# A change to a kernel

A Trainium2 kernel in raw Bass. Each change is traced through the code before it is run; then its result is given, and at the end why.

## The inputs

From the reference program:

~~~python
D_MODEL = 1024
BATCH = 1
SEQ = 512
DEPTH = 2
DEC_BATCH = 8
DEC_SEQ = 4
PAST_LEN = 512
PAGE_SIZE = 128
N_MIXERS = 2
N_CONV_LAYERS = (DEPTH + 1) // 2
N_SB_LAYERS = DEPTH // 2
CONV_WIDTH = 31
N_HEADS = 16
HEAD_DIM = D_MODEL // N_HEADS
Q_BLOCK = 128
N_GROUPS = 4
EXPERTS_PER_GROUP = 8
N_EXPERTS = N_GROUPS * EXPERTS_PER_GROUP
TOP_K_FINE = 2
D_EXPERT = D_MODEL // 4
NORM_EPS = 1e-6
LN_EPS = 1e-5
SB_BIAS_INIT = -6.0
kernel_name = "hybrid_conformer_conv_stickbreaking_hmoe_step"
_drawn_inputs = setup_inputs
def setup_inputs(seed: int = 0) -> dict:
    key = jax.random.key(seed)
    ks = jax.random.split(key, 32)
    f32 = jnp.float32
    def nrm(k, shape, scale):
        return jax.random.normal(k, shape, f32) * scale
    n_pages = PAST_LEN // PAGE_SIZE
    n_used = DEC_BATCH * n_pages
    n_pool = n_used + n_used // 4
    perm = jax.random.permutation(ks[5], n_pool)
    page_table = perm[:n_used].reshape(DEC_BATCH, n_pages).astype(jnp.int32)
    D = D_MODEL
    return {
        "x_prompt": nrm(ks[0], (BATCH, SEQ, D), 1.0),
        "x_sample": nrm(ks[1], (DEC_BATCH, DEC_SEQ, D), 1.0),
        "state_conv": nrm(ks[2], (N_CONV_LAYERS, DEC_BATCH, CONV_WIDTH - 1, D), 1.0),
        "cache_k": nrm(ks[3], (N_SB_LAYERS, n_pool, PAGE_SIZE, N_HEADS, HEAD_DIM), 1.0),
        "cache_v": nrm(ks[4], (N_SB_LAYERS, n_pool, PAGE_SIZE, N_HEADS, HEAD_DIM), 1.0),
        "page_table": page_table,
        "norm_mix": 1.0 + nrm(ks[6], (DEPTH, D), 0.05),
        "norm_ffn": 1.0 + nrm(ks[7], (DEPTH, D), 0.05),
        "norm_final": 1.0 + nrm(ks[8], (D,), 0.05),
        "conv_w_pw1": nrm(ks[9], (N_CONV_LAYERS, D, 2 * D), D ** -0.5),
        "conv_b_pw1": nrm(ks[10], (N_CONV_LAYERS, 2 * D), 0.02),
        "conv_w_dw": nrm(ks[11], (N_CONV_LAYERS, CONV_WIDTH, D), CONV_WIDTH ** -0.5),
        "conv_b_dw": nrm(ks[12], (N_CONV_LAYERS, D), 0.02),
        "conv_ln_g": 1.0 + nrm(ks[13], (N_CONV_LAYERS, D), 0.05),
        "conv_ln_b": nrm(ks[14], (N_CONV_LAYERS, D), 0.02),
        "conv_w_pw2": nrm(ks[15], (N_CONV_LAYERS, D, D), D ** -0.5),
        "conv_b_pw2": nrm(ks[16], (N_CONV_LAYERS, D), 0.02),
        "sb_w_qkv": nrm(ks[17], (N_SB_LAYERS, D, 3 * D), D ** -0.5),
        "sb_w_o": nrm(ks[18], (N_SB_LAYERS, D, D), D ** -0.5),
        "sb_logit_bias": SB_BIAS_INIT + nrm(ks[26], (N_SB_LAYERS, N_HEADS), 0.1),
        "moe_w_coarse": nrm(ks[19], (DEPTH, D, N_GROUPS), D ** -0.5),
        "moe_b_coarse": nrm(ks[20], (DEPTH, N_GROUPS), 0.01),
        "moe_w_fine": nrm(ks[21], (DEPTH, N_GROUPS, D, EXPERTS_PER_GROUP), D ** -0.5),
        "moe_b_fine": nrm(ks[22], (DEPTH, N_GROUPS, EXPERTS_PER_GROUP), 0.01),
        "moe_w_gate": nrm(ks[23], (DEPTH, N_EXPERTS, D, D_EXPERT), D ** -0.5),
        "moe_w_up": nrm(ks[24], (DEPTH, N_EXPERTS, D, D_EXPERT), D ** -0.5),
        "moe_w_down": nrm(ks[25], (DEPTH, N_EXPERTS, D_EXPERT, D), D_EXPERT ** -0.5),
    }
def setup_inputs(seed=0):
    import zlib
    import numpy as np
    out = dict(_drawn_inputs(seed))
    spreads = {}
    factors = {'sb_logit_bias': 31.688,
     'moe_b_coarse': 4.832,
     'moe_b_fine': 3.698,
     'cache_k': 8.0,
     'cache_v': 8.0,
     'sb_w_o': 8.0}
    for name, (base, spread) in spreads.items():
        noise = np.random.default_rng([zlib.crc32(name.encode()), seed]).standard_normal(out[name].shape)
        drawn = base * np.exp(spread * noise) if base else spread * noise
        out[name] = __import__('jax').numpy.asarray(drawn.astype(out[name].dtype))
    for name, factor in factors.items():
        out[name] = (out[name] * factor).astype(out[name].dtype)
    return out
~~~

## The kernel

This version passes the check below. Parts that the changes do not touch are left out, as marked.

~~~python
import concourse.bass as bass
from concourse import mybir
import numpy as np
from contextlib import ExitStack
F32 = mybir.dt.float32
BF16 = mybir.dt.bfloat16
I32 = mybir.dt.int32
U32 = mybir.dt.uint32
ALU = mybir.AluOpType
ACT = mybir.ActivationFunctionType
AX = mybir.AxisListType
P = 128
D = 1024
KT = D // P
SEQ = 512
DB, DS = 8, 4
NS = DB * DS
TOK = SEQ + NS
NB = SEQ // P + 1
ROWS = [P] * (SEQ // P) + [NS]
HALF = TOK // 2
W = 31
TAPS_PE, TAPS_LAST = 7, 14
DIAGS = TAPS_LAST
HIST = W - 1
STREAM = HIST + SEQ + DB * (HIST + DS)
SAMPLE0 = HIST + SEQ
NH, DH = 16, 64
PAST, PAGE = 512, 128
NPG = PAST // PAGE
NG, EPG = 4, 8
NE = NG * EPG
NR = 8 + NE
FE = D // 4
CAP = 64
OVERS = -(-TOK // CAP) - 1
RIN, RDN, EARLY = 6, 7, 5
FAR = 1.0e6
IDLE = 4096.0
NORM_EPS, LN_EPS = 1e-6, 1e-5
NEG = -1.0e30
SOFT = 30.0
V_DW, V_MIX, V_FFN, V_B1, V_BDW, V_LNG, V_LNB, NV = 0, 31, 33, 35, 37, 38, 39, 40
A_HN = 0
A_HT = A_HN + NB * D
A_XS = A_HT + KT * TOK + 32
FG = 2 * KT * FE
FD = FE * D // P
A_FFN = 5120
A_IN = 6080
A_DOWN = A_IN + RIN * FG
A_LG = A_DOWN + RDN * FD
A_END = A_LG + NB * NR
A_W2 = A_LG - KT * D
class Chain:
    def __init__(self, eng, sem):
        self.eng, self.sem, self.n = eng, sem, 0
    def __call__(self, ins):
        self.n += 1
        ins.then_inc(self.sem, 1)
        self.eng.wait_ge(self.sem, self.n)
class LoopChain:
    def __init__(self, eng, sem, it, per):
        self.eng, self.sem, self.it, self.per, self.n = eng, sem, it, per, 0
    def __call__(self, ins):
        self.n += 1
        assert self.n <= self.per
        ins.then_inc(self.sem, 1)
        self.eng.wait_ge(self.sem, self.it * self.per + self.n)
class Kernel:
    def __init__(self, nc, ctx, dram):
# ... lines 72 to 75 left out
        self.arena = self.sb("arena", [P, A_END])
        self.ident = self.sb("ident", [P, P])
        self.before = self.sb("before", [P, P])
# ... lines 79 to 82 left out
        self.iota = self.sb("iota", [P, NE])
        self.gtab = self.sb("gtab", [P, NE // 2])
# ... lines 85 to 98 left out
        self.feed = [None, None]
        self.psum = ctx.enter_context(nc.psum_tensor("psum", [P, 8 * 512], F32))
        self.ps = [self.psum[:, 512 * i:512 * i + 512] for i in range(8)]
        self.hn_dram = nc.dram_tensor("rows_in", [TOK, D], F32, kind="Internal").ap()
        self.y_dram = nc.dram_tensor("rows_out", [2 * TOK, D], F32, kind="Internal").ap()
# ... lines 104 to 107 left out
        return self.sems[-1]
    def settle(self, eng):
        eng.sem_inc(self.settled, 1)
    def recycle(self):
        self.nc.clear_and_free_semaphores(self.sems)
        self.nc.all_engine_barrier()
        self.sems = []
    def region(self, at, *dims):
        n = 1
        for x in dims:
            n *= x
        assert at + n <= A_END
        v = self.arena[:, at:at + n]
        if len(dims) == 1:
            return v
        names = "abcd"[:len(dims)]
        return v.rearrange(f"p ({' '.join(names)}) -> p {' '.join(names)}", **dict(zip(names[1:], dims[1:])))
    def HN(self):
        return self.region(A_HN, NB, D)
    def HT(self):
        return self.region(A_HT, KT, TOK)
class Feed:
    def __init__(self, K, layer):
        self.K, self.layer = K, layer
        self.s_in = [K.sem(f"ffn{layer}_win{u}") for u in range(RIN)]
        self.s_down = [K.sem(f"ffn{layer}_wdown{u}") for u in range(RDN)]
        self.s_rows = K.sem(f"ffn{layer}_rows_in")
    def into(self, sp, e):
        load_expert_in(self.K, sp, self.layer, e, (e + 1) % RIN, self.s_in[(e + 1) % RIN])
    def down(self, sp, e):
        load_expert_down(self.K, sp, self.layer, e, (e + 1) % RDN, self.s_down[(e + 1) % RDN])
    def early(self, sp):
        for e in range(EARLY):
            self.into(sp, e)
        for e in range(2 * self.layer):
            self.down(sp, e)
    def late(self, sp, router):
        if self.layer == 1:
            self.into(sp, EARLY)
        for e in range(2 * self.layer, RDN - 1):
            self.down(sp, e)
        sp.wait_ge(router.s["sums"], NB)
    def rest(self, sp):
        if self.layer == 0:
            self.into(sp, EARLY)
        self.down(sp, RDN - 1)
    def landed_in(self, eng, e):
        eng.wait_ge(self.s_in[(e + 1) % RIN], 32 * (e // RIN + 1))
    def landed_down(self, eng, e):
        eng.wait_ge(self.s_down[(e + 1) % RDN], 16 * (e // RDN + 1))
ORDER = (0, 1, NB - 1, 2, 3)
LAST = NB - 1
class RouterRows:
    def __init__(self, K, layer, added, added_s, at):
        self.K, self.layer, self.added, self.added_s = K, layer, added, added_s
        self.s = {n: K.sem(f"router{layer}_{n}") for n in ("square", "root", "rs", "hn", "turned", "xt", "xtb", "sums", "lg", "zero")}
        self.XT = [K.region(at + D * v, KT, P) for v in range(2)]
        self.t_ps = K.psum[:, 0:2 * 512].rearrange("p (k t) -> p k t", t=P)
        self.l_ps = K.ps[3][:, 0:NB * NR].rearrange("p (b r) -> p b r", b=NB)
    def whole(self, eng, i):
        b = ORDER[i]
        if b == NB - 1:
            eng.wait_ge(self.added_s, 1)
        else:
            eng.wait_ge(self.added, 2 * b + 2)
    def act_scaled(self, act, i):
        K, s, b = self.K, self.s, ORDER[i]
        r, HN, a = ROWS[ORDER[i]], self.K.HN(), self.K.nc.scalar
        self.whole(act, i)
        a.activation(HN[0:r, b, :], K.X[0:r, b, :], ACT.Square, accum_out=K.ss[0:r, b:b + 1]).then_inc(s["square"], 1)
        act.wait_ge(s["square"], i + 1)
        a.activation(K.rstd[0:r, b:b + 1], K.ss[0:r, b:b + 1], ACT.Sqrt, bias=K.eps[0:r, :], scale=1.0 / D).then_inc(s["root"], 1)
        act.wait_ge(s["rs"], i + 1)
        a.activation(HN[0:r, b, :], K.X[0:r, b, :], ACT.Copy, scale=K.rstd[0:r, b:b + 1]).then_inc(s["hn"], 1)
        act.wait_ge(s["hn"], i + 1)
        act.dma_start(K.hn_dram[P * b:P * b + r], HN[0:r, b, :]).then_inc(K.feed[self.layer].s_rows, 16)
    def act_turned(self, act, i):
        r = ROWS[ORDER[i]]
        act.wait_ge(self.s["turned"], i + 1)
        if i >= 2:
            act.wait_ge(self.s["sums"], i - 1)
        if i < LAST:
            self.K.nc.scalar.activation(self.XT[i % 2][:, :, 0:r], self.t_ps[:, :, 0:r], ACT.Copy).then_inc(self.s["xt"], 1)
        else:
            self.K.nc.scalar.activation(self.XT[i % 2][:, 0:4, :], self.t_ps[:, 0:4, :], ACT.Copy).then_inc(self.s["xt"], 1)
    def pe_turned(self, pe, i, k0, k1):
        K, b = self.K, ORDER[i]
# ... lines 195 to 204 left out
    def pe_sums(self, pe, i):
        K, b = self.K, ORDER[i]
# ... lines 207 to 210 left out
        for k in range(KT):
            if i == LAST and k == 4:
                pe.wait_ge(self.s["xtb"], 1)
            last = K.nc.tensor.matmul(self.l_ps[0:r, b, :], self.XT[i % 2][:, k, 0:r], K.wr[:, self.layer, k, :], start=(k == 0), stop=(k == KT - 1))
# ... lines 215 to 219 left out
        K, b = self.K, ORDER[i]
# ... lines 221 to 223 left out
    def dve_logits(self, dve, i):
        K, b = self.K, ORDER[i]
# ... lines 226 to 230 left out
        K.nc.vector.scalar_tensor_tensor(out=K.lg[0:r, b, :], in0=self.l_ps[0:r, b, :], scalar=K.rstd[0:r, b:b + 1],
                                         in1=K.br[0:r, self.layer, :], op0=ALU.mult, op1=ALU.add).then_inc(self.s["lg"], 1)
# ... lines 233 to 294 left out
    K.QT, K.KTr = K.region(at, KT, TOK), K.region(at + KT * TOK, KT, TOK)
    K.VN = K.HN()
    at += 2 * KT * TOK
    K.a0 = at
    K.kv_early = at + KT * TOK + NB * D + 4 * KT * P
    K.kv_late = at
    K.keys_in = [K.kv_early, K.kv_early + NPG * D]
    K.values_in = [K.kv_late, K.kv_late + NPG * D]
    K.s_qw = [K.nc.alloc_semaphore(name=f"qkv_w{u}") for u in range(4)]
def attention_layout(K):
    K.s_keys = [K.sem(f"pages_keys{v}") for v in range(2)]
    K.s_values = [K.sem(f"pages_values{v}") for v in range(2)]
    K.ptab = K.sb("ptab", [1, DB * NPG], I32)
    K.sbb = K.sb("sbb", [P, NH])
    K.s_small = K.sem("attn_small")
# ... lines 310 to 316 left out
def stage_qkv(K):
# ... lines 318 to 326 left out
    def chunk_landed(eng, i):
        eng.wait_ge(qkv_chunk_sem(K, i), 16 if i < 2 else 16 * (i // 2))
    def chunk_used(eng, i):
        if 4 <= i < 8:
            eng.wait_ge(s["step"], NB * (i - 3))
        else:
            eng.wait_ge(s["p1"], 2 * (i + 1) if i < 4 else 2 * (i - 3))
# ... lines 334 to 337 left out
    with nc.Block() as block:
# ... lines 339 to 431 left out
        def tile_out(eng, q, t, n, copy):
            eng.wait_ge(s["p1" if n else "p0"], KT * q + t + 1)
            copy((K.KTr, K.QT)[q][:, t, n * HALF:(n + 1) * HALF], K.ps[tile_bank(q, t) + n][:, 0:HALF]).then_inc(s["v" if n else "a"], 1)
        def step_out(eng, t, copy, sem):
            c, b = divmod(t, NB)
            eng.wait_ge(s["step"], t + 1)
# ... lines 438 to 443 left out
        def rows_out(eng, g, copy, sem):
            b, h = divmod(g, 2)
            eng.wait_ge(s["turned"], g + 1)
            copy(KN[0:ROWS[b], b, h * 512:(h + 1) * 512], K.ps[6 + h][0:ROWS[b], :]).then_inc(sem, 1)
        @block.scalar
        def _(act):
            a = nc.scalar
            plain = lambda o, i: a.activation(o, i, ACT.Copy)
# ... lines 452 to 459 left out
            for t in range(KT):
                tile_out(act, 1, t, 0, lambda o, i: a.activation(o, i, ACT.Copy, scale=DH ** -0.5))
# ... lines 462 to 474 left out
def stage_sample_attention(K):
# ... lines 476 to 482 left out
    PAIRS = DB // 2
# ... lines 484 to 490 left out
    def rows(*dims, r=P):
# ... lines 492 to 498 left out
    lo, sp_, A = rows(NK), rows(NK), rows(NK)
    AT = rows(NPG + 1, P)
    qb = [rows(2, KT, GW) for _ in range(2)]
    neg, m01 = rows(PAIRS, NS), rows(PAIRS, NS)
    maskT = rows(DB, R, r=NS)
    Om = rows(NH // 2, DH)
    own, sel = rows(NH // 2), rows(2, 2, DS)
    hot_h, bcol = rows(NH), rows(1)
# ... lines 507 to 524 left out
    with nc.Block() as block:
# ... lines 526 to 623 left out
        def keys_out(eng, copy, on_act, p, first, last):
            for m in range(first, last):
                i = NCH * p + m
                if by_act(i) == on_act:
                    u, k = divmod(m, KT)
                    if p > 0:
                        eng.wait_ge(s["z"], p)
                    eng.wait_ge(s["t"], i + 1)
                    copy(KS[u][:, k, :], K.ps[TB[i % 3]][:]).then_inc(s["ka" if on_act else "kd"], 1)
        @block.scalar
        def _(act):
            a = nc.scalar
            a.preload_act_table_set("natural_log_exp_and_others")
            def keys(p, first, last):
                keys_out(act, lambda o, i: a.activation(o, i, ACT.Copy), True, p, first, last)
            keys(0, 0, NCH)
            for p in range(PAIRS):
# ... lines 641 to 654 left out
                a.activation(AT[:, 0:NPG, :], K.ps[7].rearrange("p (g r) -> p g r", r=P), ACT.Copy)
                a.activation(AT[0:NS, NPG, :], ATn, ACT.Copy).then_inc(s["at"], 1)
# ... lines 657 to 744 left out
    K.wo = K.region(A_W2, KT, D)
    K.s_wo = K.sem("wo")
# ... lines 747 to 884 left out
                below(diag2(t), 2)
                return below(Y(t)[:, 1, HQ:YW], 1)
            def diagonal_x(t):
                return below(t[:, 0:P], 1)
            for e in range(NH):
                pool.wait_ge(s["my"], e + 1)
                diagonals_y(sp_[e % 2]).then_inc(s["smy"], 1)
                if e >= 1:
                    pool.wait_ge(s["eay"], e)
                    diagonals_y(A[(e - 1) % 3]).then_inc(s["amy"], 1)
                    pool.wait_ge(s["eax"], e)
                    diagonal_x(A[(e - 1) % 3]).then_inc(s["amx"], 1)
                pool.wait_ge(s["mx"], e + 1)
                diagonal_x(sp_[e % 2]).then_inc(s["smx"], 1)
            pool.wait_ge(s["eay"], NH)
            diagonals_y(A[(NH - 1) % 3]).then_inc(s["amy"], 1)
            pool.wait_ge(s["eax"], NH)
            diagonal_x(A[(NH - 1) % 3]).then_inc(s["amx"], 1)
def stage_project(K):
    nc = K.nc
    s = {n: K.sem(f"wo_{n}") for n in ("y", "ys", "added", "added_s")}
    K.feed[1] = Feed(K, 1)
    OT, GW = K.HT(), P // 4
    rows = RouterRows(K, 1, s["added"], s["added_s"], A_IN + 6 * FG)
    with nc.Block() as block:
        @block.sync
        def _(sp):
            K.feed[1].early(sp)
            sp.wait_ge(s["y"], 8)
            sp.wait_ge(s["ys"], 1)
            K.feed[1].late(sp, rows)
        @block.gpsimd
        def _(pool):
            nc.gpsimd.memset(K.lg[:, NB - 1, :], 0.0).then_inc(rows.s["zero"], 1)
        @block.tensor
        def _(pe):
            def y(b, n, k0, k1):
                i = 2 * b + n
                if k0 == 0 and i >= 4:
                    pe.wait_ge(s["added"], i - 3)
                for k in range(k0, k1):
                    last = nc.tensor.matmul(K.ps[4 + i % 4][:], OT[:, k, b * P:(b + 1) * P], K.wo[:, k, n * 512:(n + 1) * 512],
                                            start=(k == 0), stop=(k == KT - 1))
                if k1 == KT:
                    last.then_inc(s["y"], 1)
            def ys():
                for k in range(KT):
                    for j in range(4):
                        last = nc.tensor.matmul(K.ps[2][GW * j:GW * (j + 1), 0:2 * P], OT[:, k, SEQ:TOK], K.wo[:, k, 2 * P * j:2 * P * (j + 1)],
                                                start=(k == 0), stop=(k == KT - 1))
                last.then_inc(s["ys"], 1)
            rows.pe_program(pe, y, ys)
        @block.scalar
        def _(act):
            nc.scalar.preload_act_table_set("sqrt_and_others")
            rows.act_program(act)
        @block.vector
        def _(dve):
            def add(b, n):
                i = 2 * b + n
                dve.wait_ge(s["y"], i + 1)
                x = K.X[:, b, n * 512:(n + 1) * 512]
# ... lines 947 to 953 left out
            rows.dve_program(dve, add, add_s)
def conv_places(K):
    K.c_w = [K.region(19600 + u * 2 * KT * P, KT, 2, P) for u in range(3)]
    K.c_hist = K.region(25744, 2, D)
    K.w2 = K.region(A_W2, KT, D)
    K.s_cw = [K.sem(f"conv_w{u}") for u in range(3)]
    K.s_hist, K.s_w2, K.s_b2 = K.sem("conv_hist"), K.sem("conv_w_pw2"), K.sem("conv_b_pw2")
    K.b2 = K.region(27792, D)
    K.s_br = K.sem("setup_br")
# ... lines 963 to 966 left out
def stage_conv(K):
# ... lines 968 to 973 left out
    K.feed[0] = Feed(K, 0)
    names = ("projg", "proj", "histT", "histout", "sig", "glu", "diag", "ptap", "zero", "tap", "halves", "sprod", "sred", "sample", "c", "sq",
             "stat", "st", "var", "root", "rows", "spread", "centred", "scaled", "act", "y", "ys", "added", "added_s", "bias", "turned", "tail", "wr")
# ... lines 977 to 989 left out
    rows, low, place = K.region(A_W2, D), K.region(A_W2 + D, 2), K.region(A_W2 + D + 2, 2, NB, 2)
# ... lines 991 to 1012 left out
    router = RouterRows(K, 0, s["added"], s["added_s"], A_IN + 2 * D)
    with nc.Block() as block:
        @block.sync
        def _(sp):
# ... lines 1017 to 1022 left out
            sp.dma_start(K.c_hist[0:DB // 2 * HIST], d["state_conv"][0].rearrange("(a s) t c -> (s t) a c", a=2)).then_inc(K.s_hist, 16)
            load_conv_weights(K, sp, 1)
            sp.dma_start(K.b2, d["conv_b_pw2"].partition_broadcast(P)).then_inc(K.s_b2, 16)
            load_conv_weights(K, sp, 2)
            sp.dma_start(K.dealt[:], d["norm_ffn"].rearrange("a (p k) -> p a k", k=KT)).then_inc(K.s_br, 16)
            sp.dma_start(d["conv_state_s"][0, :, 0:HIST - DS, :], d["state_conv"][0, :, DS:HIST, :]).then_inc(s_st, 16)
            for i in range(2):
                sp.dma_start(K.wr[:, i, :, 0:NG], d["moe_w_coarse"][i].rearrange("(k p) g -> p k g", p=P)).then_inc(K.s_br, 16)
                for g in range(NG):
                    sp.dma_start(K.wr[:, i, :, 8 + EPG * g:8 + EPG * (g + 1)],
                                 d["moe_w_fine"][i, g].rearrange("(k p) e -> p k e", p=P)).then_inc(K.s_br, 16)
                sp.dma_start(K.br[:, i, 0:NG], d["moe_b_coarse"][i:i + 1, :].partition_broadcast(P)).then_inc(K.s_br, 16)
                sp.dma_start(K.br[:, i, 8:NR], d["moe_b_fine"][i:i + 1].rearrange("a g e -> a (g e)").partition_broadcast(P)).then_inc(K.s_br, 16)
            for ct in range(3, KT):
                sp.wait_ge(s["proj"], ct - 2)
                load_conv_weights(K, sp, ct)
            sp.dma_start(K.w2, d["conv_w_pw2"][0].rearrange("(k p) c -> p k c", p=P)).then_inc(K.s_w2, 16)
            sp.wait_ge(s_st, 16)
            sp.wait_ge(K.s_br, 16 * (2 * (NG + 3) + 1))
            sp.wait_ge(s["tail"], 4)
            sp.dma_start(d["conv_state_p"][0, 0], tail[0:HIST, 0, :]).then_inc(s_out, 16)
            for q in range(DB):
                sp.dma_start(d["conv_state_s"][0, q, HIST - DS:HIST, :], tail[DS * q:DS * (q + 1), 1, :]).then_inc(s_out, 16)
            sp.wait_ge(s["ptap"], KT)
            sp.wait_ge(s["sample"], KT)
            sp.wait_ge(s["halves"], KT)
            sp.wait_ge(s["bias"], 1)
            K.feed[0].early(sp)
            sp.wait_ge(s_out, 16 * (1 + DB))
            sp.wait_ge(s["y"], 8)
            sp.wait_ge(s["ys"], 1)
            K.feed[0].late(sp, router)
        @block.gpsimd
        def _(pool):
            chain = Chain(pool, s_pool)
            nc.gpsimd.memset(K.ident[:], 0.0)
            nc.gpsimd.memset(K.before[:], 0.0)
            nc.gpsimd.memset(K.negtri[:], 0.0)
            nc.gpsimd.memset(K.ones[:], 1.0)
            nc.gpsimd.memset(K.negones[:], -1.0)
            nc.gpsimd.memset(K.wr[:, :, :, NG:8], 0.0)
            nc.gpsimd.memset(K.br[:, :, NG:8], NEG)
            chain(nc.gpsimd.memset(K.ones16[:], 1.0))
            nc.gpsimd.affine_select(out=K.ident[:], in_=K.ident[:], compare_op=ALU.not_equal, fill=1.0, base=0,
                                    pattern=[[-1, P]], channel_multiplier=1).then_inc(s_c, 1)
            nc.gpsimd.affine_select(out=K.before[:], in_=K.before[:], compare_op=ALU.is_ge, fill=1.0, base=0,
                                    pattern=[[-1, P]], channel_multiplier=1)
            nc.gpsimd.affine_select(out=K.negtri[:], in_=K.negtri[:], compare_op=ALU.is_gt, fill=-1.0, base=0,
                                    pattern=[[1, P]], channel_multiplier=-1)
            nc.gpsimd.iota(K.iota[:], pattern=[[1, NE]], base=0, channel_multiplier=0, allow_small_or_imprecise_dtypes=True)
            nc.gpsimd.iota(K.count[0][:], pattern=[[32, 4], [1, 8], [8, 4]], base=0, channel_multiplier=0, allow_small_or_imprecise_dtypes=True)
            nc.gpsimd.iota(K.count[1][:], pattern=[[32, 4], [-1, 8], [8, 4]], base=7, channel_multiplier=0, allow_small_or_imprecise_dtypes=True)
            nc.gpsimd.iota(K.gtab[:], pattern=[[P, NE // 2]], base=0, channel_multiplier=0, allow_small_or_imprecise_dtypes=True)
            nc.gpsimd.iota(low[:, 0:1], pattern=[[0, 1]], base=0, channel_multiplier=1, allow_small_or_imprecise_dtypes=True)
            nc.gpsimd.iota(place[:, 0], pattern=[[P, NB], [0, 2]], base=-int(IDLE), channel_multiplier=1, allow_small_or_imprecise_dtypes=True)
            nc.gpsimd.iota(place[:, 1], pattern=[[P, NB], [TOK, 2]], base=-int(IDLE), channel_multiplier=1, allow_small_or_imprecise_dtypes=True).then_inc(s_place, 1)
            nc.gpsimd.memset(K.lg[:, NB - 1, :], 0.0).then_inc(router.s["zero"], 1)
            nc.gpsimd.memset(U[:, :, 0:HIST], 0.0).then_inc(s["zero"], 1)
            pool.wait_ge(K.s_b2, 16)
            pool.wait_ge(n0["out"], NB)
            for b, r in enumerate(ROWS):
                last = nc.gpsimd.tensor_tensor(K.X[0:r, b, :], K.X[0:r, b, :], K.b2[0:r], ALU.add)
            last.then_inc(s["bias"], 1)
# ... lines 1086 to 1097 left out
        def _(pe):
# ... lines 1099 to 1140 left out
            for k in range(KT):
                last = nc.tensor.transpose(K.ps[4][:, k * NV:(k + 1) * NV], rows[0:NV, k * P:(k + 1) * P], K.ident[0:NV, 0:NV])
# ... lines 1143 to 1167 left out
            pe.wait_ge(s["rows"], 1)
# ... lines 1169 to 1195 left out
            router.pe_program(pe, y, ys)
        @block.scalar
        def _(act):
            a = nc.scalar
            act.dma_start(rows[V_DW:V_DW + W], d["conv_w_dw"][0]).then_inc(s_vec, 16)
            act.dma_start(rows[V_MIX:V_MIX + 2], d["norm_mix"]).then_inc(s_vec, 16)
            act.dma_start(rows[V_FFN:V_FFN + 2], d["norm_ffn"]).then_inc(s_vec, 16)
            act.dma_start(rows[V_B1:V_B1 + 2], d["conv_b_pw1"].rearrange("a (h c) -> (a h) c", h=2)).then_inc(s_vec, 16)
            for r, n in ((V_BDW, "conv_b_dw"), (V_LNG, "conv_ln_g"), (V_LNB, "conv_ln_b")):
                act.dma_start(rows[r:r + 1], d[n]).then_inc(s_vec, 16)
# ... lines 1206 to 1213 left out
            def diagonals(ct):
                if ct >= 2:
                    act.wait_ge(s["ptap"], ct - 1)
                for j in range(ntaps[ct]):
                    last = a.activation(diag[ct % 2][:, j, :], K.ident[:], ACT.Copy, scale=vec[:, ct, V_DW + j:V_DW + j + 1])
# ... lines 1219 to 1237 left out
            for q in range(4):
                r = HIST if q < 2 else NS
                a.activation(tail[0:r, q // 2, q % 2 * 512:(q % 2 + 1) * 512], K.ps[q][0:r, :], ACT.Copy).then_inc(s["tail"], 1)
# ... lines 1241 to 1250 left out
            router.act_program(act)
        @block.vector
        def _(dve):
# ... lines 1254 to 1362 left out
            v.reciprocal(rstd, rstd).then_inc(s["rows"], 1)
# ... lines 1364 to 1383 left out
            router.dve_program(dve, add, add_s)
def in_place(K, u):
    return K.region(A_IN + u * FG, 2, KT, FE)
def down_place(K, u):
    return K.region(A_DOWN + u * FD, FE // P, D)
def load_expert_in(K, sp, layer, e, u, sem):
    into = in_place(K, u)
    for m, name in enumerate(("moe_w_gate", "moe_w_up")):
        sp.dma_start(into[:, m], K.d[name][layer, e].rearrange("(p k) f -> p k f", p=P)).then_inc(sem, 16)
def load_expert_down(K, sp, layer, e, u, sem):
    sp.dma_start(down_place(K, u), K.d["moe_w_down"][layer, e].rearrange("(p j) c -> p j c", p=P)).then_inc(sem, 16)
def stage_ffn(K, layer):
    nc, d = K.nc, K.d
    L = f"ffn{layer}_"
    NJ = FE // P
    PAIRS = NE // 2
    HN, HT = K.HN(), K.HT()
    s = {n: K.sem(L + n) for n in (
        "member", "rank", "exp", "exps", "chain", "clear", "late",
        "oh", "idx", "ix", "xt", "xe", "gu", "silu", "h", "ht", "hT", "y", "ya", "yv")}
    t = {n: K.sem(L + "tail_" + n) for n in ("gain", "added", "added_s", "square", "square_s", "root", "root_s", "rs", "rs_s", "diag", "turned", "out_s", "row", "row_s", "weighted_s", "scaled_s", "stored")}
    o = {n: K.sem(L + "over_" + n) for n in ("oh", "idx", "ix", "gather", "xt", "xe", "gu", "silu", "h", "ht", "hT", "y", "ya", "yv", "store", "sent", "w", "chain")}
    feed = K.feed[layer]
    s_rows = feed.s_rows
    s_gather, s_gather1, s_store = K.sem(f"{L}gather"), K.sem(f"{L}gather_pair1"), K.sem(f"{L}store")
# ... lines 1409 to 1415 left out
    XR, XE, yo = small(D), small(KT, P), small(D)
    gs, h, hT = (small(NJ, P) for _ in range(3))
    OH = small(NB * 2 * P // 2).bitcast(BF16).rearrange("p (c t) -> p c t", t=P)
    t12, posg = small(NB, 2, NE), small(PAIRS, NB * 2)
    assert at[0] <= A_FFN
    at[0] = A_FFN
    lg = K.lg
    cm, fm, f8 = (small(NB, 8) for _ in range(3))
    ci, fi = (small(NB, 8).bitcast(U32) for _ in range(2))
    og = small(NB, NG)
    prod = small(NB, NG, EPG)
    gi, fidx, e12 = small(NB, 1), small(NB, 2), small(NB, 2)
    m12 = small(NB, 2, NE)
    mm16 = small(NB * NE // 2).bitcast(BF16).rearrange("p (b e) -> p b e", e=NE)
    r12, far, near, pos = (small(NB, 2) for _ in range(4))
    ex, esum, gtop, w1, mx = small(NB, NG + 1), small(NB, 1), small(NB, 1), small(NB, 1), small(1)
    cnt = small(NE)
    idx = small(PAIRS + 1, 2).bitcast(I32)
    assert at[0] <= A_IN, at[0]
    ranks = K.ps[4][:, 0:NB * NE].rearrange("p (b r) -> p b r", b=NB)
    counts = K.ps[5][:, 0:NE]
    ix_ps = K.ps[3][:, 0:3]
    xt_ps = K.psum[:, 6 * 512:8 * 512].rearrange("p (k t) -> p k t", t=P)
    mm = nc.tensor.matmul
    reg = lambda eng, ap, hi: eng.value_load(ap, min_val=0, max_val=hi)
    half = (slice(0, CAP), slice(CAP, 2 * CAP))
    flat = lambda t: t.rearrange("p (j t) -> p j t", t=P)
    hflat = h.rearrange("p j f -> p (j f)")
    vgain = K.dealt[:, layer, :].unsqueeze(2).to_broadcast([P, KT, P])
    w_in = lambda e: in_place(K, (e + 1) % RIN)
    w_down = lambda e: down_place(K, (e + 1) % RDN)
    Y = [K.region(A_IN + 5 * FG + 2 * D * b, 2, D) for b in range(4)] + [K.region(A_IN + FG, 2, D)]
    final_gain = K.region(A_IN + 3 * FG, D)
    squares = [K.region(A_HN + D * b, D) for b in range(NB)]
    halves = [K.psum[:, 2048 * i:2048 * i + 2048].rearrange("p (k t) -> p k t", t=2 * P) for i in range(2)]
    small_t = K.ps[7][:, 256:256 + KT * NS].rearrange("p (k t) -> p k t", t=NS)
    mix = V_MIX + 1
    def which_slots(oh):
        for b, r in enumerate(ROWS):
            for j in range(2):
                last = mm(ix_ps, oh[0:r, 2 * b + j, :], K.hl[0:r, b, j, :], start=(b == 0 and j == 0), stop=(b == NB - 1 and j == 1))
        return last
    def rows_turned(xr):
        for k in range(KT):
            last = nc.tensor.transpose(xt_ps[:, k, :], xr[:, k::KT], K.ident[:])
        return last
    def gate_up(out, ws, xe):
        for k in range(KT):
            for q, w in enumerate(ws):
                last = mm(out[half[q], :].rearrange("t (m f) -> t m f", m=2), xe[:, k, half[q]], w[:, :, k, :], start=(k == 0), stop=(k == KT - 1))
        return last
    def hidden_turned():
        for j in range(NJ):
            last = nc.tensor.transpose(K.ps[2][:, j * P:(j + 1) * P], hflat[:, j::NJ], K.ident[:])
        return last
    def down(ws):
        for n in range(2):
            for j in range(NJ):
                for q, w in enumerate(ws):
                    last = mm(K.ps[4 + n][half[q], :], hT[:, j, half[q]], w[:, j, n * 512:(n + 1) * 512], start=(j == 0), stop=(j == NJ - 1))
        return last
    def one_hot(oh, places, table):
        return nc.vector.tensor_tensor(oh, K.count[table][:].unsqueeze(1).to_broadcast([P, 2 * NB, P]), places.unsqueeze(2).to_broadcast([P, 2 * NB, P]), ALU.is_equal)
    def slots_out(g):
        return nc.vector.tensor_scalar(idx[:, g, :], ix_ps[:, 0:2], ix_ps[:, 2:3], IDLE, ALU.add, ALU.add)
    def fetch(xr, g):
        return nc.gpsimd.indirect_dma_start(xr, None, K.hn_dram, bass.IndirectOffsetOnAxis(ap=idx[:, g, 0:1], axis=0), bounds_check=TOK - 1, oob_is_err=False)
    def send(y, g):
        return nc.gpsimd.indirect_dma_start(K.y_dram, bass.IndirectOffsetOnAxis(ap=idx[:, g, 1:2], axis=0), y, None, bounds_check=2 * TOK - 1, oob_is_err=False)
    with nc.Block() as block:
        @block.sync
        def _(sp):
            sp.wait_ge(s_gather, 16)
            feed.rest(sp)
            for n in range(RIN // 2, PAIRS + 1):
                for e in (2 * n, 2 * n + 1):
                    if e < NE:
                        sp.wait_ge(s["gu"], (e - RIN) // 2 + 1)
                        feed.into(sp, e)
                for e in (2 * n - 2, 2 * n - 1):
                    if e >= RDN:
                        sp.wait_ge(s["y"], (e - RDN) // 2 + 1)
                        feed.down(sp, e)
            if layer == 1:
                sp.wait_ge(s["gu"], PAIRS - 2)
                sp.dma_start(final_gain, d["norm_final"].partition_broadcast(P)).then_inc(t["gain"], 16)
            sp.wait_ge(s["late"], 1)
            sp.wait_ge(s["y"], PAIRS)
            flag = reg(sp, K.over[0:1, 0:1], 1)
            with sp.If(flag > 0):
                with sp.Fori(1, 1 + OVERS) as c:
                    with sp.Fori(0, PAIRS) as g:
                        n = PAIRS * c + g - PAIRS
                        sp.wait_ge(o["y"], n + 1)
                        for u in range(2):
                            load_expert_in(K, sp, layer, 2 * g + u, u, o["w"])
                            load_expert_down(K, sp, layer, 2 * g + u, u, o["w"])
                sp.wait_ge(o["sent"], 1 + OVERS * PAIRS)
            sp.wait_ge(s_store, 16 * PAIRS)
            for b in (LAST, 0, 1, 2, 3):
                rows = K.y_dram.rearrange("(j t) c -> t j c", t=TOK)[P * b:P * b + ROWS[b]]
                sp.dma_start(Y[b][0:ROWS[b]], rows).then_inc(s_back[b], 16)
            if layer == 0:
                load_qkv_chunk(K, sp, 0)
                load_qkv_chunk(K, sp, 1)
            else:
                for b in (0, 1, LAST, 2, 3):
                    if b == LAST:
                        sp.wait_ge(t["row_s"], 1)
                        sp.dma_start(d["y_sample"].rearrange("s t c -> (s t) c"), Y[b][0:NS, 0, :]).then_inc(t["stored"], 16)
                    else:
                        sp.wait_ge(t["row"], b + 1)
# ... lines 1528 to 1530 left out
        def _(pe):
# ... lines 1532 to 1544 left out
            def rows_in(g):
# ... lines 1546 to 1551 left out
                rows_turned(yo if g == 1 else XR).then_inc(s["xt"], 1)
            def products(g):
                pe.wait_ge(s["hT"], g + 1)
                if g >= 1:
                    pe.wait_ge(s["ya"], g)
                    pe.wait_ge(s["yv"], g)
                for e in (2 * g, 2 * g + 1):
                    feed.landed_down(pe, e)
                down([w_down(e) for e in (2 * g, 2 * g + 1)]).then_inc(s["y"], 1)
# ... lines 1561 to 1563 left out
            for g in range(PAIRS):
# ... lines 1565 to 1568 left out
                for e in es:
                    feed.landed_in(pe, e)
                gate_up(K.ps[g % 2], [w_in(e) for e in es], XE).then_inc(s["gu"], 1)
# ... lines 1572 to 1580 left out
            pe.wait_ge(s["late"], 1)
            flag = reg(pe, K.over[0:1, 0:1], 1)
            with pe.If(flag > 0):
                pe.wait_ge(s["ya"], PAIRS)
                pe.wait_ge(s["yv"], PAIRS)
                pe.sem_inc(o["y"], 1)
                pe.sem_inc(o["idx"], 1)
                with pe.Fori(0, OVERS * PAIRS) as n:
# ... lines 1589 to 1593 left out
                    rows_turned(XR).then_inc(o["xt"], 1)
# ... lines 1595 to 1597 left out
                    gate_up(K.ps[0], [in_place(K, u) for u in range(2)], XE).then_inc(o["gu"], 1)
# ... lines 1599 to 1603 left out
                    down([down_place(K, u) for u in range(2)]).then_inc(o["y"], 1)
            if layer == 0:
                for i, b in enumerate((0, 1, LAST, 2, 3)):
                    r = ROWS[b]
                    pe.wait_ge(t["diag"], i + 1)
                    if b == 2:
                        pe.wait_ge(t["out_s"], 1)
                    into = small_t if b == LAST else halves[b // 2][:, :, P * (b % 2):P * (b % 2 + 1)]
                    for k in range(KT):
                        last = mm(into[:, k, :], K.X[0:r, b, k * P:(k + 1) * P], K.scaled[i % 2][0:r, 0:r], start=True, stop=True)
                    last.then_inc(t["turned"], 1)
        @block.gpsimd
        def _(pool):
            pool.wait_ge(s_rows, 16 * NB)
            nc.gpsimd.memset(XR, 0.0).then_inc(s["clear"], 1)
            nc.gpsimd.memset(yo, 0.0).then_inc(s["clear"], 1)
            pool.wait_ge(s["clear"], 2)
            def gather(g):
                pool.wait_ge(s["ix"], g + 1)
                if g == 1:
                    fetch(yo, g).then_inc(s_gather1, 16)
                    return
                if g == 2:
                    pool.wait_ge(s["xt"], 1)
                elif g >= 3:
                    pool.wait_ge(s["xt"], g)
                fetch(XR, g).then_inc(s_gather, 16)
            for g in range(3):
                gather(g)
            for g in range(PAIRS):
                if g + 3 < PAIRS:
                    gather(g + 3)
                pool.wait_ge(s["ya"], g + 1)
                pool.wait_ge(s["yv"], g + 1)
                send(yo, g).then_inc(s_store, 16)
            pool.wait_ge(s["late"], 1)
            flag = reg(pool, K.over[0:1, 0:1], 1)
            with pool.If(flag > 0):
                pool.wait_ge(s_store, 16 * PAIRS)
                pool.sem_inc(o["sent"], 1)
                with pool.Fori(0, OVERS * PAIRS) as n:
                    pool.wait_ge(o["ix"], n + 1)
                    K.settle(pool)
                    fetch(XR, PAIRS).then_inc(o["gather"], 16)
                    pool.wait_ge(o["ya"], n + 1)
                    pool.wait_ge(o["yv"], n + 1)
                    K.settle(pool)
                    send(yo, PAIRS).then_inc(o["store"], 16)
                    pool.wait_ge(o["store"], 16 * n + 16)
                    pool.sem_inc(o["sent"], 1)
            x = K.X[0:NS, LAST, :]
            for j in range(2):
                pool.wait_ge(t["weighted_s"], j + 1)
                nc.gpsimd.tensor_tensor(x, Y[LAST][0:NS, j, :], x, ALU.add).then_inc(t["added_s"], 1)
                pool.wait_ge(t["added_s"], j + 1)
            if layer == 1:
                pool.wait_ge(t["scaled_s"], 1)
                pool.wait_ge(t["gain"], 16)
                nc.gpsimd.tensor_tensor(Y[LAST][0:NS, 0, :], Y[LAST][0:NS, 1, :], final_gain[0:NS], ALU.mult).then_inc(t["row_s"], 1)
        @block.scalar
        def _(act):
            a = nc.scalar
            act.wait_ge(s["exp"], 1)
            a.activation(ex, ex, ACT.Exp).then_inc(s["exps"], 1)
            a.preload_act_table_set("silu_and_others")
            def result(g):
                act.wait_ge(s["y"], g + 1)
                if g >= 1:
                    act.wait_ge(s_store, 16 * g)
                a.activation(yo[:, 0:512], K.ps[4][:], ACT.Copy).then_inc(s["ya"], 1)
            for g in range(PAIRS):
                act.wait_ge(s["gu"], g + 1)
                if g >= 1:
                    act.wait_ge(s["h"], g)
                a.activation(gs, flat(K.ps[g % 2][:, 0:FE]), ACT.Silu).then_inc(s["silu"], 1)
                if g >= 1:
                    result(g - 1)
            result(PAIRS - 1)
            act.wait_ge(s["late"], 1)
            flag = reg(act, K.over[0:1, 0:1], 1)
            with act.If(flag > 0):
                with act.Fori(0, OVERS * PAIRS) as n:
                    act.wait_ge(o["gu"], n + 1)
                    K.settle(act)
                    a.activation(gs, flat(K.ps[0][:, 0:FE]), ACT.Silu).then_inc(o["silu"], 1)
                    act.wait_ge(o["y"], n + 2)
                    act.wait_ge(o["sent"], n + 1)
                    K.settle(act)
                    a.activation(yo[:, 0:512], K.ps[4][:], ACT.Copy).then_inc(o["ya"], 1)
            a.preload_act_table_set("sqrt_and_others")
            def squared(b):
                act.wait_ge(t["added"], 2 * b + 2)
                a.activation(squares[b], K.X[:, b, :], ACT.Square, accum_out=K.ss[:, b:b + 1]).then_inc(t["square"], 1)
                act.wait_ge(t["square"], b + 1)
                a.activation(K.rstd[:, b:b + 1], K.ss[:, b:b + 1], ACT.Sqrt, bias=K.eps[:], scale=1.0 / D).then_inc(t["root"], 1)
            def squared_s():
                act.wait_ge(t["added_s"], 2)
                a.activation(squares[LAST][0:NS], K.X[0:NS, LAST, :], ACT.Square, accum_out=K.ss[0:NS, LAST:NB]).then_inc(t["square_s"], 1)
                act.wait_ge(t["square_s"], 1)
                a.activation(K.rstd[0:NS, LAST:NB], K.ss[0:NS, LAST:NB], ACT.Sqrt, bias=K.eps[0:NS], scale=1.0 / D).then_inc(t["root_s"], 1)
            def half_out(i):
                act.wait_ge(t["turned"], 5 if i else 2)
                for k in range(KT // 2):
                    a.activation(HT[:, k, 2 * P * i:2 * P * (i + 1)], halves[i][:, k, :], ACT.Copy, scale=K.vec[:, k, mix:mix + 1])
            act.wait_ge(s_back[LAST], 16)
            for j in range(2):
                a.activation(Y[LAST][0:NS, j, :], Y[LAST][0:NS, j, :], ACT.Copy, scale=K.wts[0:NS, LAST, j:j + 1]).then_inc(t["weighted_s"], 1)
# ... lines 1711 to 1714 left out
            if layer == 1:
                act.wait_ge(t["rs_s"], 1)
                a.activation(Y[LAST][0:NS, 1, :], K.X[0:NS, LAST, :], ACT.Copy, scale=K.rstd[0:NS, LAST:NB]).then_inc(t["scaled_s"], 1)
            if layer == 0:
                half_out(0)
            squared(3)
            if layer == 0:
                half_out(1)
        @block.vector
        def _(dve):
# ... lines 1725 to 1745 left out
            do(v.tensor_tensor(m12, K.iota[:].unsqueeze(1).unsqueeze(1).to_broadcast([P, NB, 2, NE]), e12.unsqueeze(3).to_broadcast([P, NB, 2, NE]), ALU.is_equal))
# ... lines 1747 to 1751 left out
            do(v.tensor_tensor(t12, m12, ranks.unsqueeze(2).to_broadcast([P, NB, 2, NE]), ALU.mult))
# ... lines 1753 to 1755 left out
            do(v.tensor_tensor(pos, pos, far, ALU.add))
            p10 = pos.rearrange("p b j -> p (b j)")
            do(v.tensor_tensor(posg, p10.unsqueeze(1).to_broadcast([P, PAIRS, 2 * NB]), K.gtab[:].unsqueeze(2).to_broadcast([P, PAIRS, 2 * NB]), ALU.subtract))
            def hot(g):
                if g >= 1:
                    dve.wait_ge(s["idx"], g)
                one_hot(OH, posg[:, g, :], g % 2).then_inc(s["oh"], 1)
            def slots(g):
                dve.wait_ge(s["idx"], g + 1)
                slots_out(g).then_inc(s["ix"], 1)
            def rows_in(g):
                dve.wait_ge(s["xt"], g + 1)
                if g >= 1:
                    dve.wait_ge(s["gu"], g)
                v.tensor_tensor(XE[:, 0:4], xt_ps[:, 0:4], vgain[:, 0:4], ALU.mult)
                v.tensor_tensor(XE[:, 4:KT], xt_ps[:, 4:KT], vgain[:, 4:KT], ALU.mult).then_inc(s["xe"], 1)
            def results():
                dve.wait_ge(s["exps"], 1)
                do(v.tensor_reduce(esum, ex[:, :, 0:NG], AX.X, ALU.add))
                do(v.reciprocal(gtop, esum))
                do(v.tensor_scalar(w1, ex[:, :, NG:NG + 1], 1.0, None, ALU.add))
                do(v.reciprocal(w1, w1))
                do(v.tensor_tensor(K.wts[:, :, 0:1], gtop, w1, ALU.mult))
                do(v.tensor_tensor(K.wts[:, :, 1:2], K.wts[:, :, 0:1], ex[:, :, NG:NG + 1], ALU.mult))
                do(v.tensor_copy(cnt, counts))
                do(v.tensor_reduce(mx, cnt, AX.X, ALU.max))
                do(v.tensor_scalar(mx, mx, float(CAP), None, ALU.is_gt))
                v.tensor_copy(K.over[:], mx).then_inc(s["late"], 1)
            def result(g):
                dve.wait_ge(s["y"], g + 1)
                if g >= 1:
                    dve.wait_ge(s_store, 16 * g)
                v.tensor_copy(yo[:, 512:D], K.ps[5][:]).then_inc(s["yv"], 1)
            hot(0)
            slots(0)
            hot(1)
            slots(1)
            hot(2)
            results()
            slots(2)
            hot(3)
            rows_in(0)
            for g in range(PAIRS):
                dve.wait_ge(s["silu"], g + 1)
                if g >= 1:
                    dve.wait_ge(s["ht"], g)
                v.tensor_tensor(h, gs, flat(K.ps[g % 2][:, FE:2 * FE]), ALU.mult).then_inc(s["h"], 1)
                if g + 1 < PAIRS:
                    rows_in(g + 1)
                if g >= 1:
                    result(g - 1)
                dve.wait_ge(s["ht"], g + 1)
                v.tensor_copy(hT, flat(K.ps[2][:, 0:FE])).then_inc(s["hT"], 1)
                if g + 3 < PAIRS:
                    slots(g + 3)
                if g + 4 < PAIRS:
                    hot(g + 4)
            result(PAIRS - 1)
            flag = reg(dve, K.over[0:1, 0:1], 1)
            with dve.If(flag > 0):
                dve.wait_ge(s_store, 16 * PAIRS)
                with dve.Fori(0, OVERS) as c:
                    it = LoopChain(dve, o["chain"], c, 7)
# ... lines 1819 to 1826 left out
                    with dve.Fori(0, PAIRS) as g:
# ... lines 1828 to 1851 left out
                        v.tensor_copy(yo[:, 512:D], K.ps[5][:]).then_inc(o["yv"], 1)
# ... lines 1853 to 1879 left out
            if layer == 0:
# ... lines 1881 to 1914 left out
        K = Kernel(nc, ctx, dram)
# ... lines 1916 to 1955 left out
~~~

## The check

Each version is built for the chip and then run in the instruction-level simulator with its race detector on. The run must end, and the outputs must be finite and agree with the reference within bounds. A version can fail by a data race, a semaphore race, a deadlock, NaN or inf, wrong values, a read of memory that it has not written, or a refusal by the build. The simulator fills memory that was never written with NaN and refuses most reads of bytes that still belong to an earlier tile. The race detector takes semaphore waits and drains, with what follows from them, as order. Queue order serves between TensorE's matmuls and transposes, except in the row-tile case below; on another engine it does not order a compute instruction's write after an earlier compute instruction's read, whatever the distance. It also counts as data races, when nothing orders them, two engines on one PSUM bank and 32-partition quadrant, reads included; two matmuls from different row tiles of one tiling mode into one bank and quadrant; and two Pool instructions in which different Q7 cores both read or both write the same 16 partitions, the cores being counted from each operand's start partition. A wait on an engine's compute instruction covers its earlier compute instructions. Most reads of SBUF or PSUM bytes last written under another tensor's name are refused, padding included.

## Change 1, to the kernel above

~~~diff
--- before.py
+++ after.py
@@ -34,7 +34,7 @@
 FE = D // 4
 CAP = 64
 OVERS = -(-TOK // CAP) - 1
-RIN, RDN, EARLY = 6, 7, 5
+RIN, RDN, EARLY = 7, 5, 5
 FAR = 1.0e6
 IDLE = 4096.0
 NORM_EPS, LN_EPS = 1e-6, 1e-5
@@ -135,26 +135,21 @@
     def into(self, sp, e):
         load_expert_in(self.K, sp, self.layer, e, (e + 1) % RIN, self.s_in[(e + 1) % RIN])
     def down(self, sp, e):
-        load_expert_down(self.K, sp, self.layer, e, (e + 1) % RDN, self.s_down[(e + 1) % RDN])
+        load_expert_down(self.K, sp, self.layer, e, e % RDN, self.s_down[e % RDN])
     def early(self, sp):
         for e in range(EARLY):
             self.into(sp, e)
-        for e in range(2 * self.layer):
-            self.down(sp, e)
-    def late(self, sp, router):
-        if self.layer == 1:
-            self.into(sp, EARLY)
-        for e in range(2 * self.layer, RDN - 1):
+    def late(self, sp, free, router):
+        self.down(sp, 0)
+        self.down(sp, 1)
+        self.into(sp, free)
+        for e in range(2, RDN):
             self.down(sp, e)
         sp.wait_ge(router.s["sums"], NB)
-    def rest(self, sp):
-        if self.layer == 0:
-            self.into(sp, EARLY)
-        self.down(sp, RDN - 1)
     def landed_in(self, eng, e):
         eng.wait_ge(self.s_in[(e + 1) % RIN], 32 * (e // RIN + 1))
     def landed_down(self, eng, e):
-        eng.wait_ge(self.s_down[(e + 1) % RDN], 16 * (e // RDN + 1))
+        eng.wait_ge(self.s_down[e % RDN], 16 * (e // RDN + 1))
 ORDER = (0, 1, NB - 1, 2, 3)
 LAST = NB - 1
 class RouterRows:
@@ -912,7 +907,7 @@
             K.feed[1].early(sp)
             sp.wait_ge(s["y"], 8)
             sp.wait_ge(s["ys"], 1)
-            K.feed[1].late(sp, rows)
+            K.feed[1].late(sp, 6, rows)
         @block.gpsimd
         def _(pool):
             nc.gpsimd.memset(K.lg[:, NB - 1, :], 0.0).then_inc(rows.s["zero"], 1)
@@ -1051,7 +1046,7 @@
             sp.wait_ge(s_out, 16 * (1 + DB))
             sp.wait_ge(s["y"], 8)
             sp.wait_ge(s["ys"], 1)
-            K.feed[0].late(sp, router)
+            K.feed[0].late(sp, 5, router)
         @block.gpsimd
         def _(pool):
             chain = Chain(pool, s_pool)
@@ -1443,7 +1438,7 @@
     hflat = h.rearrange("p j f -> p (j f)")
     vgain = K.dealt[:, layer, :].unsqueeze(2).to_broadcast([P, KT, P])
     w_in = lambda e: in_place(K, (e + 1) % RIN)
-    w_down = lambda e: down_place(K, (e + 1) % RDN)
+    w_down = lambda e: down_place(K, e % RDN)
     Y = [K.region(A_IN + 5 * FG + 2 * D * b, 2, D) for b in range(4)] + [K.region(A_IN + FG, 2, D)]
     final_gain = K.region(A_IN + 3 * FG, D)
     squares = [K.region(A_HN + D * b, D) for b in range(NB)]
@@ -1486,15 +1481,15 @@
         @block.sync
         def _(sp):
             sp.wait_ge(s_gather, 16)
-            feed.rest(sp)
-            for n in range(RIN // 2, PAIRS + 1):
-                for e in (2 * n, 2 * n + 1):
+            feed.into(sp, 6 - layer)
+            for n in range(1, PAIRS):
+                for e in (2 * n + RIN - 2, 2 * n + RIN - 1):
                     if e < NE:
-                        sp.wait_ge(s["gu"], (e - RIN) // 2 + 1)
+                        sp.wait_ge(s["gu"], n)
                         feed.into(sp, e)
-                for e in (2 * n - 2, 2 * n - 1):
-                    if e >= RDN:
-                        sp.wait_ge(s["y"], (e - RDN) // 2 + 1)
+                for e in (2 * n + RDN - 4, 2 * n + RDN - 3):
+                    if n >= 2 and e < NE:
+                        sp.wait_ge(s["y"], n - 1)
                         feed.down(sp, e)
             if layer == 1:
                 sp.wait_ge(s["gu"], PAIRS - 2)
~~~

### Trace

1. Hunks, in order.
- Constants: RIN 6→7, RDN 7→5. Touches `A_DOWN`, `A_LG`, `A_W2`, and the lengths of `s_in` and `s_down`.
- `Feed`: the down slot becomes `e % RDN`. `early` no longer loads downs. `late` loads down 0, 1, then `into(free)`, then down 2..4. `rest` is gone. `landed_down` follows the new slot.
- `stage_project`: `late(sp, 6, rows)`.
- `stage_conv`: `late(sp, 5, router)`.
- `w_down`: slot `e % RDN`.
- `stage_ffn` sync queue: `feed.into(sp, 6 - layer)` and a rewritten refill loop over `gu` and `y`. `final_gain` and `Y` are not edited but sit at fixed multiples of FG inside the rings.

2. Layout, in fp32 columns. KT=8, FE=256, so FG = 4096 and FD = 2048. A_IN = 6080. Before: A_DOWN = 6080+24576 = 30656 and A_LG = 30656+14336 = 44992. After: A_DOWN = 6080+28672 = 34752 and A_LG = 34752+10240 = 44992. A_LG, A_W2 = 36800 and A_END do not move, so there is no space question. New input slots: 0 at 6080, 1 at 10176, 2 at 14272, 3 at 18368, 4 at 22464, 5 at 26560, 6 at 30656 (ending 34752). Down slots: 34752, 36800, 38848, 40896, 42944.

3. Do the early loads hit anything new? `early` loads e=0..4 into slots 1..5, columns 10176..30656, the same range as before. The down loads removed from layer 1's early part leave less in flight. This closes.

4. Do the late loads hit live data in layer 1? Down 0..4 cover 34752..44992, overlapping `K.wo` at 36800. They follow `sp.wait_ge(s["y"], 8)` and `sp.wait_ge(s["ys"], 1)`, after which every matmul reading `K.wo` is complete. `into(6)` goes to slot (6+1)%7 = 0, 6080..10176, over part of HT (5120..9472). OT is read by the same matmuls, so the same waits cover it. Router XT sits at A_IN+6*FG = 30656..32704, which is slot 6. That slot is filled by `into(5)` only in the FFN stage, after `sp.wait_ge(router.s["sums"], NB)`. This closes.

5. Layer 0: `into(5)` goes to slot 6, 30656..34752, in the late part. Router XT is at A_IN+2*D = 8128..10176, inside slot 0, filled later by `into(6)` after `sums`. Columns 30656..32704 previously got their first weights in `rest`. Is something of the conv stage still live there? Printed conv regions are `c_w` 19600..25744, `c_hist` up to 27792, `b2` up to 28816, and `w2`, `rows`, `low` and `place` from 36800 on. Other conv regions are in omitted lines. The load comes after `y` 8, `ys` 1 and all nine `s_out` stores, so the pw2 products are finished. Nothing printed conflicts; the omitted placements stay undecided.

6. Semaphore counts. Input slot u holds e = u-1+7k for u≥1, and slot 0 holds e = 6+7k. In both cases e//7 = k, and each fill adds 2·16, so `32 * (e // RIN + 1)` matches: e=6 waits for 32, e=13 for 64, e=30 (slot 3) for 160, its fifth fill after 2, 9, 16, 23. Down: e=0 waits for 16 on slot 0, e=31 (slot 1) for 16·7 after 1, 6, 11, 16, 21, 26. A refill comes only after a product that itself waited for the prior fill, so two fills of one slot do not mix on its semaphore. This closes.

7. Refill loop, input side. The pairs are (2n+5, 2n+6) with wait `gu >= n`.
- n=1: e=7, 8 into slots 1, 2, whose old experts 0, 1 were read by pair 0, done at gu 1.
- n=12: e=29, 30 into slots 2, 3. The old experts 22, 23 belong to pair 11, done at gu 12.
- n=13: e=31 only, over expert 24 of pair 12, gu 13.
Every expert 7..31 is loaded once, and 0..6 come from early, late and `6 - layer`. The waits match.

8. Refill loop, down side. The pairs are (2n+1, 2n+2) for n≥2 with wait `y >= n-1`.
- n=2: e=5, 6 replace 0, 1 of pair 0, y 1.
- n=8: e=17, 18 replace 12, 13 of pair 6, y 7.
- n=15: e=31 replaces 26 of pair 13, y 14.
All of 5..31 are covered.

9. Can sync and TensorE wait on each other? At trip n, sync waits for gu n, whose last pair n-1 needs experts up to 2n-1. Inputs up to 2n+4 are already queued. Wait y n-1 needs downs up to 2n-3, and 2n are already queued. Neither wait needs a load behind it. The exact order of `products` in the TensorE loop is partly omitted, but no printed line puts a cycle here.

10. Fixed addresses in the rings. `Y[0..3]` starts at A_IN+5*FG = 26560 and runs to 34752, over slots 5 and 6. `Y[LAST]` is at 10176, slot 1. Their reads from `y_dram` come after `sp.wait_ge(s["y"], PAIRS)` and `s_store` 16·PAIRS, so all expert products are finished. The overflow loop reuses input and down slots 0 and 1 after the same `y` wait. Both close.

11. `final_gain = K.region(A_IN + 3 * FG, D)` occupies 18368..19392, the first 1024 columns of input slot 3. The write is issued in layer 1 by
`sp.wait_ge(s["gu"], PAIRS - 2)` and then `sp.dma_start(final_gain, ...)`, so at gu 14, with pairs 0..13 done. Who uses slot 3 last? With RIN=6, (e+1)%6 = 3 gives e = 2, 8, 14, 20, 26; the last, 26, is in pair 13, done at gu 14, so the old wait was exact. With RIN=7, (e+1)%7 = 3 gives e = 2, 9, 16, 23, 30. Expert 30 is in pair 15, whose gate and up products complete only at gu 16.

12. Is there another order between that DMA and pair 15? Sync loads expert 30 at n=12. Afterwards it waits for gu 13, for y up to 14 (n=15) and for gu 14. y 14 covers pair 13. None of these covers pair 15. TensorE's pair 15 waits on `landed_in(pe, 30)`, on slot 3's `s_in`, and the printed lines give it no wait on `t["gain"]`; that semaphore is waited on near the end by `pool.wait_ge(t["gain"], 16)`. So `gate_up` reads `w[:, :, k, :]` of expert 30, including the gate matrix's k = 0..3 at 18368..19392, while the gain DMA may be writing those columns.

13. The gain DMA and expert 30's gate DMA also write the same bytes, and sync has no wait on that load's own semaphore. The Trainium skill's DMA page says that two DMAs on one queue are not ordered and that only the full completion semaphore orders them. This step does not show a write-write race beside the write-read one. If the gain lands before pair 15's matmuls have read those columns, expert 30's gate values are wrong.

14. Weighing. The loads, counts and ring refills hold together, and the conv placement in omitted lines stays a lesser uncertainty. The overlap on slot 3 exists on every run of layer 1, whatever the routing, since all 16 pairs run. No wait separates the `final_gain` DMA from pair 15's matmuls. Wrong values would follow from it, but the race detector would meet the unordered accesses first. The forecast is a data race in SBUF at columns 18368..19392.

Verdict before the run: it fails with a data race (chance of passing: 3 in 100).

### Result

The version failed with a data race.

~~~text
RaceCondition: Single-core race (core 0)
WRITE(arena) without proper synchronization with prior op READ(arena) which is PE instruction #3586, but this WRITE is only synchronized with PE instructions through #3583. The current op is SDMA packets on HWDGE queue of SP (qSPDynamicHW) engines 0,1,2,3,4,5,6,7,8,9,10,11,12,13,14,15 (#363 on engine 0).
Prior Instruction I-8931 :  PE Matmult wait:S[ffn1_win4]>=160 out=[dt.float32@psum_set+512:[[4096, 64], [1, 512]]] in=[dt.float32@arena_set+18368:[[45192, 128], [2048, 2], [1, 256]], dt.float32@arena_set+1024:[[45192, 128], [1, 64]]] start_tensor_calc=True stop_tensor_calc=False tile_size=(128, 64) tile_position=(0, 0) 
Current Instruction I-7954 :  SP DMACopy wait:S[ffn1_gu]>=14 out=[dt.float32@arena_set+18368:[[45192, 128], [1, 1024]]] in=[dt.float32@norm_final_set:[[0, 128], [1, 1024]]] queue=qSPDynamicHW mode=Copy oob_is_err=True cce_op=AluOpType.bypass single_packet=False ant_dge_precooked=True  update:S[ffn1_tail_gain]+=16
~~~

## Trying a fix

Steps 11 to 13 found it: the write at arena column 18368 is the `final_gain` DMA, held only by `ffn1_gu` >= 14, and the prior read is a pair 15 matmul on expert 30, which waited for `ffn1_win4` >= 160.

~~~diff
--- before.py
+++ after.py
@@ -1493,5 +1493,5 @@
                         feed.down(sp, e)
             if layer == 1:
-                sp.wait_ge(s["gu"], PAIRS - 2)
+                sp.wait_ge(s["gu"], PAIRS)
                 sp.dma_start(final_gain, d["norm_final"].partition_broadcast(P)).then_inc(t["gain"], 16)
             sp.wait_ge(s["late"], 1)
~~~

At `gu` 16 pair 15 has read slot 3, and its own wait covers the landing of expert 30, so both the read and the earlier write come before the gain DMA. All weight loads outside the overflow loop are queued before this wait, so it closes no cycle. The address stays clear of `Y` and of the overflow loop's slots 0 and 1. A fault in omitted tail lines, hidden until now, is the remaining risk. Chance of passing: 93 in 100.

The patched version passed the check.

The run confirms that gain write and pair 15 are ordered in the simulator; the patched version was not run on a chip. "held only by `ffn1_gu` >= 14" overlooks `y` >= 14, passed on trip n=15, which does not cover pair 15 either. The `ffn1_win4` >= 160 on the prior read is, by `(e + 1) % RIN`, the wait for expert 31's load. The wait that covers the landing of expert 30 is pair 15's other one, on `ffn1_win3`. The patch cures the fault and keeps the whole change. The gain load may no longer run beside pair 15's gate and up products, and that overlap was the fault. Pair 15's down products may still run beside it. Down slot 2, `A_DOWN + 2 * FD`, is another place by the printed lines (not run).

## Why change 1 failed

A buffer at a fixed address in a ring that must keep its value past the ring's last use may be written only after the last tenant's load has landed and its last read is done. The code decides this. Before the change that tenant belonged to pair 13, which the wait for 14 covered. With no wait for pair 15, a chip may give it gain values as weights (not run). The Trainium skill's DMA page adds that one queue does not order a DMA's write after an earlier DMA's write, and that the completion semaphore does.

The trace in hindsight. The forecast was right, and steps 11 and 12 decided it. Step 13's pair, the gain DMA and expert 30's own load, is not named by the message. In the patched version pair 15's products follow that load's landing and the gain now waits for them. Step 5 rested on left-out conv placements and step 9 partly on the omitted TensorE loop; the patched version ran to its end with no race or deadlock reported at either place.

To carry over. When a ring's depth changes, recompute the last tenant of every slot that a fixed-address buffer overlays, and check that the buffer's wait still covers that tenant's last read and its load.
